# A change to a kernel

A Trainium2 kernel in raw Bass. Each change is traced through the code before it is run; then its result is given, and at the end why.

## The inputs

From the reference program:

~~~python
D_MODEL = 2048
BATCH = 1
SEQ = 128
DEPTH = 2
DEC_BATCH = 1
DEC_SEQ = 128
PAST_LEN = 128
GRID_W = 64
N_MIXERS = 2
NA_HEADS = 16
NA_HEAD_DIM = D_MODEL // NA_HEADS
NA_WIN_ROWS = 8
NA_WIN_COLS = 16
GLA_HEADS = 4
GLA_KEY_DIM = D_MODEL // 2
GLA_VAL_DIM = D_MODEL
GLA_DK = GLA_KEY_DIM // GLA_HEADS
GLA_DV = GLA_VAL_DIM // GLA_HEADS
GLA_GATE_RANK = 16
GLA_GATE_NORM = 16.0
GLA_CHUNK = 64
D_FF = 4 * D_MODEL
ROPE_THETA = 10000.0
EPS = 1e-6
ATTN_Q_BLOCK = 128
N_NA_LAYERS = (DEPTH + 1) // 2
N_GLA_LAYERS = DEPTH // 2
NEG_INF = -1e30
kernel_name = 'hybrid_natten_gla_diffusion_step'
_drawn_inputs = setup_inputs
def setup_inputs(seed: int = 0) -> dict:
    key = jax.random.key(seed)
    ks = jax.random.split(key, 24)
    nrm = lambda k, shape, s: jax.random.normal(k, shape, jnp.float32) * s
    d = D_MODEL
    return {
        'x_prompt': nrm(ks[0], (BATCH, SEQ, d), 1.0),
        'x_sample': nrm(ks[1], (DEC_BATCH, DEC_SEQ, d), 1.0),
        'cache_na_k': nrm(ks[2], (DEC_BATCH, N_NA_LAYERS, NA_HEADS, PAST_LEN, NA_HEAD_DIM), 1.0),
        'cache_na_v': nrm(ks[3], (DEC_BATCH, N_NA_LAYERS, NA_HEADS, PAST_LEN, NA_HEAD_DIM), 1.0),
        'state_gla': nrm(ks[4], (DEC_BATCH, N_GLA_LAYERS, 2, GLA_HEADS, GLA_DK, GLA_DV), 1.0),
        'c': nrm(ks[5], (DEC_BATCH, d), 1.0),
        'c_ctx': nrm(ks[6], (d,), 1.0),
        'w_ada': nrm(ks[7], (DEPTH, d, 6 * d), 0.5 * d ** -0.5),
        'b_ada': nrm(ks[8], (DEPTH, 6 * d), 0.01),
        'norm_g': 1.0 + nrm(ks[9], (DEPTH, 4, d), 0.01),
        'w_qkv_na': nrm(ks[10], (N_NA_LAYERS, d, 3 * d), d ** -0.5),
        'w_o_na': nrm(ks[11], (N_NA_LAYERS, d, d), d ** -0.5),
        'rpb_na': nrm(ks[12], (N_NA_LAYERS, NA_HEADS, 2 * NA_WIN_ROWS - 1, 2 * NA_WIN_COLS - 1), 0.1),
        'w_qkvg_gla': nrm(ks[13], (N_GLA_LAYERS, d, 2 * GLA_KEY_DIM + 2 * GLA_VAL_DIM), d ** -0.5),
        'w_a1_gla': nrm(ks[14], (N_GLA_LAYERS, 2, d, GLA_GATE_RANK), d ** -0.5),
        'w_a2_gla': nrm(ks[15], (N_GLA_LAYERS, 2, GLA_GATE_RANK, GLA_KEY_DIM), GLA_GATE_RANK ** -0.5),
        'b_a_gla': nrm(ks[16], (N_GLA_LAYERS, 2, GLA_KEY_DIM), 0.1),
        'g_head_gla': 1.0 + nrm(ks[17], (N_GLA_LAYERS, GLA_DV), 0.01),
        'w_o_gla': nrm(ks[18], (N_GLA_LAYERS, GLA_VAL_DIM, d), GLA_VAL_DIM ** -0.5),
        'w1_mlp': nrm(ks[19], (DEPTH, d, D_FF), d ** -0.5),
        'w2_mlp': nrm(ks[20], (DEPTH, D_FF, d), D_FF ** -0.5),
    }
def setup_inputs(seed=0):
    import zlib
    import numpy as np
    out = dict(_drawn_inputs(seed))
    spreads = {}
    factors = {'state_gla': 15.741,
     'norm_g': 3.66,
     'rpb_na': 4.019,
     'g_head_gla': 64.0,
     'cache_na_k': 8.0,
     'cache_na_v': 8.0}
    for name, (base, spread) in spreads.items():
        noise = np.random.default_rng([zlib.crc32(name.encode()), seed]).standard_normal(out[name].shape)
        drawn = base * np.exp(spread * noise) if base else spread * noise
        out[name] = __import__('jax').numpy.asarray(drawn.astype(out[name].dtype))
    for name, factor in factors.items():
        out[name] = (out[name] * factor).astype(out[name].dtype)
    return out
~~~

## The kernel

This version passes the check below. Parts that the changes do not touch are left out, as marked.

~~~python
import concourse.bass as bass
from concourse import mybir
from contextlib import ExitStack
import numpy as np
P = 128
D = 2048
KC = D // P
TOK = 128
T2 = 2 * TOK
FF = 4 * D
HID_GROUPS = FF // D
ADA = 6 * D
UNIT_ROWS = 1024
UKC = UNIT_ROWS // P
UC = 256
# ... lines 16 to 23 left out
DK = 256
DV = 512
KEY = GLA_H * DK
CHUNK = 64
# ... lines 28 to 33 left out
ADA_BLOCKS = ADA // P
# ... lines 35 to 47 left out
    after = [s > t, s < t]
# ... lines 49 to 58 left out
def build_program(nc, x_prompt, x_sample, cache_na_k, cache_na_v, state_gla, c, c_ctx, w_ada, b_ada, norm_g,
# ... lines 60 to 70 left out
    with ctx:
# ... lines 72 to 89 left out
        CB = sb("CB", [P, 2048])
# ... lines 91 to 99 left out
        WINM = sb("WINM", [P, P])
# ... lines 101 to 108 left out
        YN = D // YC
# ... lines 110 to 128 left out
        FG = FC // P
# ... lines 130 to 139 left out
        M_MLP0 = M_WO0 + D // UC
        MLP_SLABS = 2 * HID_GROUPS * D // UC
        M_QKV1 = M_MLP0 + MLP_SLABS
# ... lines 143 to 145 left out
        NB = D // UC // 2
        A_QKV0 = 2 * D // UC
        QU = 4
        NA_UNITS = M_WO0 - M_REST
# ... lines 150 to 158 stand in the diff
        QV = FROM0 + QUADS0
        QS = QV + 1
        FROM1 = QS + 1
        A_QKV1 = A_MLP0 + HID_GROUPS * PU + 1
        A_WO1 = A_QKV1
        A_MLP1 = A_WO1 + 3
        A_END = 2 * ADA // UC
        BETWEEN = {0: A_MLP0 - 1, 1: A_QKV1 - 1, 2: A_MLP1 - 1}
        QUAD_UNITS = [A_WO0] + [A_MLP0 + SKIP0 + GU * g + PU for g in range(QUADS0)]
        QUAD_UNITS += [A_WO1 + SKIP, A_WO1 + SKIP + QU, A_MLP1 + SKIP_V, A_END - QU]
        assert A_MLP1 + SKIP_V + 2 * QU - 1 == A_END
# ... lines 170 to 189 left out
        mod_done = sem("mod_done")
        square_done = sem("square_done")
        hid_hi = sem("hid_hi")
        hid_done = sem("hid_done")
        h_ready = sem("h_ready")
        squared, crossed = sem("squared"), sem("crossed")
# ... lines 196 to 201 stand in the diff
        sumsq = sem("sumsq")
        std_ready = sem("std_ready")
        x_ready = sem("x_ready")
        xn_ready = sem("xn_ready")
# ... lines 206 to 210 left out
        ROWS_TB = psum[5]
# ... lines 212 to 217 left out
        GAIN_ROW = WINM[0:2 * KC, :]
# ... lines 219 to 222 left out
        gain_rows = nc.dram_tensor("gain_rows", [4, 2, D], f32, kind="Internal").ap()
        EVAC_INCS = (2, 2, 3, 1)
        gain_ready, gain_turned, gain_row = sem("gain_ready"), sem("gain_turned"), sem("gain_row")
        gain_stored, gain_in, y_gained = sem("gain_stored"), [sem(f"gain_in{n}") for n in range(YN)], sem("y_gained")
        diag_ready = sem("diag_ready")
# ... lines 228 to 234 stand in the diff
        FLUSHES = [(A_QKV0, 32, A_WO0, 0), (32, 40, 40 - SKIP0, FROM0), (40, 64, 64 - SKIP0 - 2 * QU, FROM0 + 2),
                   (64, 80, A_WO1, QS), (80, 88, 88 - SKIP_V, FROM1), (88, A_END, A_MLP1, FROM1 + QUADS1)]
        FLUSH_AT = {(0, 0): 0, (0, 3): 1, (1, 0): 2, (2, 0): 3, (2, 3): 4, (3, 0): 5}
        ROWS = CB[:, 512:1024]
        ROWSUM_T = CB[:, 1024:1024 + P]
        QROW, QROW_V = CB[:, 1152:1152 + UC], CB[:, 1792:1792 + UC]
        PICKS, PICKS_V = CB[:, 1408:1472], SCR[:, 2 * S4 + 3840:2 * S4 + 3904]
        QUADS_VB, QUADS_SB = psum[7], psum[4]
        XF = X[:, :, :].rearrange("p b n -> p (b n)")
        QN = QU * UC
        QACC = [XF[:, D + QN * b:D + QN * b + QN] for b in range(2)]
        QTILE = [XF[:, QN * q:QN * q + QN] for q in range(2)]
        x_park = nc.dram_tensor("x_park", [P, 2, D], f32, kind="Internal").ap()
        quad_in = [sem(f"quad_in{q}") for q in range(2)]
        quad_step, quad_summed = sem("quad_step"), sem("quad_summed")
# ... lines 250 to 255 stand in the diff
        x_parked, x_back, pick_ready = [sem("x_parked0"), sem("x_parked1")], sem("x_back"), sem("pick_ready")
        NORM_OF = ((0, 0, 1, 2), (1, 0, 3, 5), (2, 1, 1, 2), (3, 1, 3, 5))
        def rows_stored(a):
            return a * 32 - A_QKV0 * 32
# ... lines 260 to 263 left out
        def output_base(m):
            return m + 4 * NB * (HID_GROUPS - 1) + 2 * NB
        def evacuated(m0, n, b):
            return m0 * 2 + (4 + 2 * sum(EVAC_INCS[:n]) + EVAC_INCS[n] * (b + 1))
# ... lines 268 to 309 left out
        def attention_tensor(pe, unit, feature_body, token_body, ada_rows):
# ... lines 311 to 355 left out
            def between(r):
                h, before = HEAD_AT.get(r), PROBS_AT.get(r)
                def point(q):
                    if q == 0 and before is not None:
                        turn_probs(before)
                    if q == 1:
                        if h is not None:
# ... lines 363 to 368 left out
                    if q == 2:
                        if h is not None:
                            cache_scores(h)
                        if before is not None:
# ... lines 373 to 394 left out
        def attention_scalar(act, split_hi, ada_row, store_row):
# ... lines 396 to 424 left out
            for r in range(SLABS):
                m, s = M_REST + r + 1, (M_REST + r + 1) % 2
                h, before = HEAD_AT.get(r), PROBS_AT.get(r)
                if before is not None:
                    turned_probs(before)
                heads = (TAIL, TAIL + 1) if r == LAST else () if h is None else (h,)
# ... lines 431 to 441 left out
                if before is not None and before % 4 == 3:
# ... lines 443 to 447 left out
        def attention_vector(dve, split_lo, evacuate, halves, quad_tile):
# ... lines 449 to 470 left out
            def evacuate_slab(r):
# ... lines 472 to 474 left out
                elif kind == "K":
                    how = lambda bank, b: halves(KR[j % 2][:, b, :], bank[:, :])
                else:
                    how = lambda bank, b: halves(OQ[:, 2 * j + b, :], bank[:, :])
                evacuate(M_REST + r, (M_REST + r) % 2, how)
            for r in range(SLABS):
                m, s = M_REST + r + 1, (M_REST + r + 1) % 2
                h, before = HEAD_AT.get(r), PROBS_AT.get(r)
                if r:
                    evacuate_slab(r - 1)
                    done = PROBS_AT.get(r - 1)
                    if done is not None and done % 4 == 3:
                        o_lo(done // 4)
                if 1 <= r <= KC:
                    quad_tile(0, r - 1, QUAD_SLOT[r - 1], (r - 1) // 2)
                split_lo(m, s, (0,))
                heads = (TAIL, TAIL + 1) if r == LAST else () if h is None else (h,)
                for x in heads:
                    maxima(x)
                if before is not None:
# ... lines 495 to 566 left out
        R_QK, R_ITEM, R_G = D // UC, D // UC + 2, 2 * D // UC
# ... lines 568 to 574 left out
        def gate_evacuated(g):
            if g >= GATES_WIDE:
                return slab_evacuated(R_G + g)
            return 4 + 2 * (M_QKV1 + R_G) + 2 * sum(GATE_INCS[:g // 2 + 1])
# ... lines 579 to 590 left out
        def gla_tensor(pe, unit, wide_unit, body, quad_rows):
# ... lines 592 to 604 left out
            def turns(n):
# ... lines 606 to 608 left out
                else:
                    pe.wait_ge(mod_done, 3)
# ... lines 611 to 633 left out
            def inner(n):
# ... lines 635 to 637 left out
                for d in range(2):
                    for j in range(2):
                        at = DK * d + P * j
                        mm(ATT_B[:, P * d:P * d + P], KDEC[:, at:at + P], QDEC[:, at:at + P], start=(j == 0),
                           stop=(j == 1))
                for d in range(2):
                    keys = slice(CHUNK * d, CHUNK * d + CHUNK)
                    q = CHUNK * (1 - d)
                    for j in range(2):
                        at = DK * d + P * j + q
                        end = mm(ATT_B[keys, P * d + q:P * d + q + CHUNK], KENDF[:, d, j, :], QDEC[:, at:at + CHUNK],
                                 start=(j == 0), stop=(j == 1))
                end.then_inc(sem("gla_att"), 1)
            def final_state(i, x):
# ... lines 652 to 654 left out
                elif i:
                    pe.wait_ge(gla_saved, 2 * i)
                else:
                    pe.wait_ge(quad_row, QV + 2)
# ... lines 659 to 674 left out
            def turn_out(h):
# ... lines 676 to 678 left out
                else:
                    pe.wait_ge(gla_saved, ITEMS)
                    pe.wait_ge(quad_row, QS + 2)
                for k in range(4 * h, 4 * h + 4):
                    bank = OUT_TB[2 * (h % 2) + (k % 4) // 2]
                    for s in range(2):
                        at = T2 * (k % 2) + TOK * s
                        end = turn(bank[:, at:at + TOK], VG[:, s, P * k:P * k + P], IDENT)
                end.then_inc(sem("gla_out_turned"), 1)
            def between(r):
                n = r - R_ITEM
                i, t = n // 2, n % 2
                def point(p):
                    if n == -1 and p == 1:
                        gates(0)
                    if n == -1 and p == 3:
                        quad_rows(QV, 3, QUADS_VB, PICKS_V)
                    if n == ITEMS and p == 1:
                        outer(n - 1)
                    if n == ITEMS and p == 2:
                        pe.wait_ge(sem("gla_exps"), ITEMS)
                        quad_rows(QS, 3, QUADS_SB, PICKS_V)
# ... lines 701 to 710 left out
                    if p == 1:
                        if t:
                            final_state(i, 2)
                        elif n:
# ... lines 715 to 727 left out
            for i in range(GLA_H):
                first = R_QK + 2 * i
                pe.wait_ge(bank_free, evacuated(M_QKV1 + R_QK, i - 2, 1) if i > 1 else (M_QKV1 + R_QK) * 2 + 2)
                points = [between(first), between(first + 1)]
# ... lines 732 to 735 left out
            for i in range(len(GATE_INCS)):
                first = R_G + 2 * i
                pe.wait_ge(bank_free, (M_QKV1 + R_G) * 2 + 2 + 2 * i)
                points = [between(first), between(first + 1)]
# ... lines 740 to 746 left out
        def gla_scalar(act, split_hi, quad_store):
# ... lines 748 to 791 left out
            for r in range(R_QK, 3 * D // UC):
# ... lines 793 to 797 left out
                if n == 0:
                    quad_store(QV, QUAD_UNITS[QV], QUADS_VB, QROW_V)
                if 0 <= n < ITEMS:
# ... lines 801 to 804 left out
                    elif n:
# ... lines 806 to 813 left out
                if n == ITEMS:
# ... lines 815 to 817 left out
                    quad_store(QS, QUAD_UNITS[QS], QUADS_SB, QROW_V)
# ... lines 819 to 828 left out
        def gla_vector(dve, link, split_lo, evacuate, value_tile, scan_tile):
# ... lines 830 to 835 left out
            def gate(n):
# ... lines 837 to 839 left out
                for d in range(2):
                    at = CHUNK - 1 + d
                    end = nc.vector.tensor_copy(
                        decay[:, d, :, 1 - d],
                        QDEC[:, DK * d:DK * d + DK].rearrange("p (j t) -> p j t", j=2)[:, :, at])
# ... lines 845 to 964 left out
        def gla_pool(pool, value_quad, quad_load, return_x):
            tt = nc.gpsimd.tensor_tensor
            linked = [0]
            def link(ins):
                linked[0] += 1
# ... lines 970 to 975 stand in the diff
                pool.dma_start(W2A[32 * d:32 * d + RANK, :], w_a2_gla[0, d]).then_inc(sem("gla_in"), 16)
                pool.dma_start(W2A[32 * d + RANK:32 * d + RANK + 1, :], b_a_gla[0, d:d + 1]).then_inc(
                    sem("gla_in"), 16)
            pool.wait_ge(x_ready, 16)
# ... lines 980 to 995 left out
            def rotate(i):
                pool.wait_ge(bank_free, slab_evacuated(R_QK + 2 * i + 1))
                for x in range(2):
                    pairs = QKB[i % 2][:, x, 1, :].rearrange("p (h x n) -> p h x n", h=2, x=2)
                    x1, x2 = pairs[:, :, 0, :], pairs[:, :, 1, :]
                    tt(ROT[0], x2, SIN, ALU.mult)
                    link(tt(ROT[1], x1, SIN, ALU.mult))
                    tt(x1, x1, COS, ALU.mult)
                    link(tt(x2, x2, COS, ALU.mult))
                    tt(x1, x1, ROT[0], ALU.subtract)
                    link(tt(x2, x2, ROT[1], ALU.add))
# ... lines 1007 to 1030 left out
        def _(sp):
# ... lines 1032 to 1039 left out
            def load_ada(a, layer, col, halves=range(2)):
                for u in halves:
                    sp.wait_ge(ada0_used if u == 0 else ada_done, a + 1)
                    src = w_ada[layer, u * UNIT_ROWS:(u + 1) * UNIT_ROWS, ds(col, UC)] \
                        .rearrange("(c p) n -> p c n", p=P)
                    sp.dma_start(ADW[:, u, :].rearrange("p (c n) -> p c n", c=UKC), src).then_inc(ada_in[u], 16)
            def stream(m, bodies, w, row, ada, a=0, layer=0, a_first=0):
                with sp.Fori(0, bodies) as i:
                    for s in range(2):
                        load_slab(i * 2 + (m + s), w, row, i * (2 * UC) + s * UC)
                        if s < ada:
                            load_ada(i * ada + (a + s), layer, i * (ada * UC) + (a + s - a_first) * UC)
# ... lines 1052 to 1105 left out
            load_ada(A_QKV0, 0, A_QKV0 * UC)
            for r in range(1, SLABS):
                load_slab(M_REST + r, wq0, 0, na_column(*ORDER[r]), 2 if r == 1 else 1)
                load_ada(A_QKV0 + r, 0, (A_QKV0 + r) * UC)
            def plan_ada(plan, first, layer, skip):
                def ada(halves):
                    if plan:
                        load_ada(first + plan[0], layer, (first + plan[0] + skip) * UC - layer * ADA, halves)
# ... lines 1114 to 1126 stand in the diff
                        if s == 1:
                            unit_ada(i, 0)
                for n in range(YN):
# ... lines 1130 to 1136 stand in the diff
                mlp_group(g, 0, M_MLP0, A_MLP0, 1)
            mlp_group(HID_GROUPS - 1, 0, M_MLP0, A_MLP0, 1, True)
            wq1 = w_qkvg_gla[0]
            for n in range(YN):
# ... lines 1141 to 1153 left out
            with sp.Fori(len(GATE_INCS), NB) as i:
# ... lines 1155 to 1159 left out
            with sp.Fori(0, HID_GROUPS) as g:
                mlp_group(g, 1, M_MLP1, None, 1)
# ... lines 1162 to 1167 left out
        def _(pe):
# ... lines 1169 to 1174 left out
            def unit(m, s, u, passes, quarter=None, between=None):
# ... lines 1176 to 1180 left out
                if quarter:
                    for part in range(2):
                        quarter(2 * u + part)
                        for number, body in enumerate(passes):
                            if part == 0 and number and number == low_from:
                                pe.wait_ge(lo_done, m * 2 + u + 3)
                            for b in range(2):
# ... lines 1188 to 1194 left out
                                elif number == low_from and part and b:
                                    end.then_inc(unit0_used, 1)
                    return
                for b in range(2):
# ... lines 1199 to 1201 left out
                    for number, body in enumerate(passes):
                        if b == 0 and number and number == low_from:
                            pe.wait_ge(lo_done, m * 2 + u + 3)
                        for k in range(UKC):
                            first, last = u == 0 and k == 0, u == 1 and k == UKC - 1
                            end = body(bank, hi, lo, b, UKC * u + k, k, first, last)
                    if u == 1:
                        end.then_inc(block_done, 1)
                    elif b == 1:
# ... lines 1211 to 1213 left out
            def features_out(act):
                def high(bank, hi, lo, b, kc, k, first, last):
                    return mm(bank[:, 0:2 * T2], hi[:, k, P * b:P * b + P], act[:, kc, 0:2 * T2], start=first, stop=False)
                def low(bank, hi, lo, b, kc, k, first, last):
                    return mm(bank[:, 0:T2], lo[:, k, P * b:P * b + P], act[:, kc, 0:T2], start=False, stop=last)
                return high, low
            def tokens_out(act):
                def body(bank, hi, lo, b, kc, k, first, last):
                    xh = act[:, kc, TOK * b:TOK * b + TOK]
                    xl = act[:, kc, T2 + TOK * b:T2 + TOK * b + TOK]
                    mm(bank[:, 0:UC], xh, hi[:, k, :], start=first, stop=False)
# ... lines 1225 to 1240 left out
            def quad_rows(q, times, bank=ROWS_TB, picks=PICKS):
                pe.wait_ge(quad_step, q * KC + (KC + 1))
                pe.wait_ge(quad_row, q + 1)
                pe.wait_ge(pick_ready, 2 * times)
                for b in range(2):
                    for j in range(QU):
                        end = mm(bank[32 * j:32 * j + 32, 0:UC], picks[:, 32 * b:32 * b + 32], QACC[b][:, UC * j:UC * j + UC],
                                 start=(b == 0), stop=(b == 1))
                end.then_inc(quad_summed, 1)
# ... lines 1250 to 1253 left out
            def step(m, s, body, ada=None, filled=None, banks_read=None):
                for u in range(2):
                    unit(m, s, u, body, filled)
                    if ada is not None and u == 0:
# ... lines 1258 to 1260 left out
            def stream(m, bodies, body, ada, a=0, filled=None, start=0, banks_read=None):
                with pe.Fori(start, bodies) as i:
# ... lines 1263 to 1282 left out
            def out_unit(m0, n, x, act, banks=YB, after=None):
                pe.wait_ge(lo_done, m0 * 2 + (4 * n + x + 3))
                for b in range(2):
# ... lines 1286 to 1288 left out
                    elif b:
# ... lines 1290 to 1297 left out
            def out_slab(m0, n, act, waits, between, f=None, banks=YB):
                pe.wait_ge(bank_free, evacuated(m0, n - 2, 1) if n > 1 else m0 * 2 + 2)
                if f is not None and n == YN - 1:
                    last_slab(m0, act, waits, between, f)
                    return
                for x in range(4):
                    waits(x)
                    out_unit(m0, n, x, act, banks)
                    if f is not None and n == 1 and x == 0:
                        turn_gain(m0, f)
                    between(n, x)
                    if f is not None and n == 0 and x == 2:
# ... lines 1310 to 1329 left out
            def planned_ada(first, plan):
                def between(n, x):
                    if first is not None and x == 2 and plan[n]:
                        ada_rows(first + plan[n][0])
# ... lines 1334 to 1380 left out
            def first_select(t):
# ... lines 1382 to 1384 left out
                at = 2 * FG * (t % 2)
                for b in range(FG):
                    end = mm(FIRST_SELB[:, at + 2 * b:at + 2 * b + 2], FIRST_ROW[t % 2][:, P * b:P * b + P], SEL,
                             start=True, stop=True)
                end.then_inc(first_sel, 1)
            def first_unit(q):
# ... lines 1391 to 1394 left out
                for b in range(2):
                    bank = psum[2 * v + b][:, :]
                    for k in range(FG):
                        kc = FG * j + k
                        xh, xl = (HM[:, kc, at:at + TOK] for at in (TOK * b, T2 + TOK * b))
# ... lines 1400 to 1424 left out
            def na_between(n, x):
# ... lines 1426 to 1428 left out
                if n == 0 and x == 1:
                    pe.wait_ge(bank_free, M_WO0 * 2 + 4)
                    quad_rows(0, 1, QUAD0_BANK)
# ... lines 1432 to 1434 left out
            def mlp(layer, m, a, f, first, groups, quads=None):
                with pe.Fori(first, groups) as g:
                    mlp_group(g, layer, m, a, f, None, quads)
            def mlp_group(g, layer, m, a, f, norm=None, quads=None):
                with pe.Fori(0, NB) as i:
                    for s in range(2):
                        slab = g * (4 * NB) + i * 2 + (m + s)
                        ada = g * PU + i + a if s == 1 and a is not None else None
# ... lines 1443 to 1456 stand in the diff
                    modulated(2)()
                planned_ada(A_QKV1, PLAN_V)(n, x)
                if n == 0 and x == 2:
                    gla_low_rank_tensor(pe)
            for n in range(YN):
                out_slab(M_QKV1, n, FULL(HM), filled(3), value_ada, None, WIDE)
            turn_out = gla_tensor(pe, unit, out_unit, tokens_out(HM), quad_rows)
# ... lines 1464 to 1474 left out
            mlp(1, M_MLP1, None, 5, 0, QUADS1, FROM1)
            mlp(1, M_MLP1, None, 5, QUADS1, HID_GROUPS - 1)
            mlp_group(HID_GROUPS - 1, 1, M_MLP1, None, 5, 3)
        @block.scalar
        def _(act):
# ... lines 1480 to 1501 left out
            def ada_row(a, first=False, bank=ROWB):
                act.wait_ge(ada_done, a + 2)
                if not first:
# ... lines 1505 to 1511 left out
            def quad_store(q, unit, bank=ROWS_TB, row=QROW):
                act.wait_ge(quad_summed, q + 2)
                act.wait_ge(quad_out, q * (16 * QU) + 16)
                actv(row, bank[:, 0:UC], ACT.Copy).then_inc(quad_row, 1)
                act.wait_ge(quad_row, q + 2)
                for j in range(QU):
                    act.dma_start(mod_rows[ds(unit + j, 1)].rearrange("o h b j n -> (o b j) h n"),
                                  row[32 * j:32 * j + 8, :].rearrange("p (h n) -> p h n", h=2)).then_inc(quad_out, 16)
            def fetch_rows(i):
                first, end, stored, quads = FLUSHES[i]
                act.wait_ge(row_out, rows_stored(stored))
                if quads:
                    act.wait_ge(quad_out, quads * (16 * QU) + 16)
                if i:
                    act.wait_ge(rows_summed, i)
                act.dma_start(ROWS[0:4 * (end - first), :],
                              mod_rows[first:end].rearrange("a h b j n -> (a h b) (j n)")).then_inc(rows_in, 16)
# ... lines 1529 to 1533 left out
            def step(m, s, ada=None, hidden=None, prefetch=True):
                if prefetch:
                    split_hi(m + 1, 1 - s)
                if ada is not None:
                    ada_row(ada[0])
                if hidden is not None:
                    round_hidden(*hidden)
                if ada is not None:
                    store_row(*ada)
            def square(x, f, n, b):
                at = SQUARED[x, f, n, b]
                row = {"x": XX, "y": YY, "g": GG2}[x]
                junk = JUNK if f < 0 else YJUNK[f]
                if at > 2:
                    act.wait_ge(squared, at - 2)
# ... lines 1549 to 1552 left out
                elif x == "y":
# ... lines 1554 to 1557 left out
                actv(junk[:, at % 2, :], src, ACT.Square, accum_out=ACC[:, row, b, n:n + 1]).then_inc(squared, 1)
# ... lines 1559 to 1562 left out
            def more_squares(f, parts):
                if f is not None and f < 3:
                    for x, n in parts:
                        for b in range(2):
                            square(x, f, int(n), b)
# ... lines 1568 to 1572 left out
            def out_slab(m0, n, ada=(), f=None, last=False, keys=0, early=False):
                m = m0 + 2 * n
                if n == 0 and f is not None:
# ... lines 1576 to 1578 left out
                    fetch_rows(FLUSH_AT[f, n])
                if f is not None and n:
                    out_squares(m0, f, n - 1)
                for a, at in ada if early else ():
                    ada_row(a)
# ... lines 1584 to 1589 stand in the diff
                if not last:
                    split_hi(m + 2, 0, range(2), keys)
# ... lines 1592 to 1599 stand in the diff
                        square("x", -1, n, b)
                norm_std(0, STD, SUMS[:, XX, :])
            def norm_std(r, std, sums):
                act.wait_ge(sumsq, r + 1)
                actv(std, sums, ACT.Sqrt, bias=EPSC[:, :], scale=1.0 / D).then_inc(std_ready, 1)
# ... lines 1605 to 1608 left out
            def modulate(f, shift, g):
                act.wait_ge(prompt_turned, 4 * f + g + 1)
                bank = PROMPT_TB[g % 2]
                for k in range(4 * g, 4 * g + 4):
                    at = P * (k % 4)
                    end = actv(SQ[:, k, 0:TOK], bank[:, at:at + P], ACT.Identity, bias=MODT[:, shift + k, 0:1],
                               scale=GAIN[:, k, 0:1])
                end.then_inc(mod_x, 1)
            def finish_stage(m0, f, layer=0, j=0):
# ... lines 1618 to 1628 left out
                if f < 3:
                    ada_row(BETWEEN[f], False, BETWEEN_ROWB)
                    modulate(f + 1, shift, 2)
                    store_row(BETWEEN[f], BETWEEN[f] + (SKIP0, SKIP, SKIP_V)[f])
# ... lines 1633 to 1662 left out
            act.sem_inc(quad_row, 1)
            act.sem_inc(quad_out, 16)
# ... lines 1665 to 1693 left out
            for n in range(YN):
                out_slab(M_WO0, n, tuple((A_WO0 + at, A_WO0 + SKIP0 + at) for at in PLAN_WO0[n]), 0)
            finish_stage(M_WO0, 0, 0, 3)
            def mlp(layer, m, a, quads, units):
# ... lines 1698 to 1704 stand in the diff
                    for s in range(2):
                        slab = g * (4 * NB) + i * 2 + (m + s)
                        ada = (g * PU + i + a, g * GU + i + (a + SKIP0)) if s == 1 and a is not None else None
                        step(slab, s, ada, (g * KC + i * 4 + (layer * HID_GROUPS * KC + 2 * s), i, s))
                if quad is not None:
                    quad_store(*quad)
                m0 = g * (4 * NB) + (m + 2 * NB)
                f = 2 * layer + 1 if complete else None
                for n in range(YN):
                    out_slab(m0, n, out_units(g, n, a), f, last and n == YN - 1)
                if complete:
                    finish_stage(m0, f, 1, 0)
            mlp(0, M_MLP0, A_MLP0, FROM0, GU)
            for n in range(YN):
                out_slab(M_QKV1, n, tuple((A_QKV1 + at, A_QKV1 + SKIP + at) for at in PLAN_V[n]), None, False, 1 if n == YN - 1 else 0)
            gla_scalar(act, split_hi, quad_store)
            for n in range(YN):
                out_slab(M_WO1, n, tuple((A_WO1 + at, A_WO1 + SKIP_V + at) for at in PLAN_WO[n]), 2, early=n == 0)
            finish_stage(M_WO1, 2, 1, 3)
            mlp(1, M_MLP1, None, FROM1, QU - 1)
        @block.vector
        def _(dve):
# ... lines 1727 to 1753 left out
            def sum_rows(i):
                rows = 4 * (FLUSHES[i][1] - FLUSHES[i][0])
                dve.wait_ge(rows_in, 16 * (i + 1))
                nc.vector.reduce_sum(ROWSUM_T[0:rows, :], ROWS[0:rows, :].rearrange("p (j n) -> p n j", j=4),
                                     AX.X).then_inc(rows_summed, 1)
            def add_biases(i):
                first, end = 2 * FLUSHES[i][0], 2 * FLUSHES[i][1]
                dve.wait_ge(rows_turned, i + 1)
                tt(MODT[:, first:end, :], ROWS_TB[:, 0:2 * (end - first)].rearrange("p (k b) -> p k b", b=2),
                   BT[:, first:end].unsqueeze(2).broadcast_to([P, end - first, 2]), ALU.add).then_inc(mod_done, 1)
                dve.wait_ge(mod_done, i + 1)
# ... lines 1765 to 1768 left out
            def halves(dst, bank):
                return nc.vector.reduce_sum(dst, bank.rearrange("p (h t) -> p t h", h=2), AX.X)
            def to_blocks(dst, first):
                return lambda i, s: lambda bank, b: halves(
                    dst[:, ds(i * 4 + (first + 2 * s + b), 1), :].rearrange("p o t -> p (o t)"), bank)
# ... lines 1774 to 1776 left out
            def store_gain(f):
                dve.wait_ge(gain_turned, f + 1)
                ts(GAIN_ROW, GAIN_TB[0:2 * KC, 0:P], 1.0, None, ALU.mult).then_inc(gain_row, 1)
# ... lines 1780 to 1785 left out
            def cross(f, n, b):
                at = 8 * f + 2 * n + b + 1
                dve.wait_ge(y_gained, at)
                dve.wait_ge(x_back, 32 + 16 * f)
                if n:
                    dve.wait_ge(crossed, at - 2)
                nc.vector.scalar_tensor_tensor(XJUNK[f][:, b, :], gained(f, b, n), 1.0, X[:, b, YC * n:YC * n + YC], ALU.mult,
                                               ALU.mult, accum_out=ACC[:, XG, b, n:n + 1]).then_inc(crossed, 1)
            def quad_tile(q, k, slot, at):
                dve.wait_ge(quad_in[slot], q * (32 * PER_SLOT[slot]) + (at * 32 + 32))
                if isinstance(k, int) and k == 0:
                    dve.wait_ge(quad_summed, q + 1)
                    for b in range(2):
                        end = ts(QACC[b], QTILE[slot], CS[:, 0, b:b + 1], None, ALU.mult)
                else:
                    dve.wait_ge(quad_step, q * KC + (k + 1))
                    for b in range(2):
# ... lines 1803 to 1811 stand in the diff
            def scan_tile(k):
                quad_tile(QS, k, QUAD_SLOT[k], QUAD_SLOT[:k].count(QUAD_SLOT[k]))
            def value_slab(n):
                m = M_QKV1 + 2 * n
# ... lines 1816 to 1820 left out
                    if k >= 0:
                        value_tile(k)
                for b in range(2):
                    evacuate_out(m, n, b, False, VG, WIDE, b + 7)
# ... lines 1825 to 1835 stand in the diff
                        for x in (range(2) if n == 2 else (2,)):
                            for b in range(2):
# ... lines 1838 to 1850 stand in the diff
                for b in range(2):
                    evacuate_out(m, n, b, add, Y, YB, b + 7)
            def evacuate_out(m, n, b, add, dst, banks, ends):
                bank, y = banks[n % 2][b][:, :], dst[:, b, YC * n:YC * n + YC]
# ... lines 1855 to 1865 left out
            def gain(layer, norm, mod, plus):
                first = ADA_BLOCKS * layer + KC * mod
                ng = NGT[:, (4 * layer + norm) * KC:(4 * layer + norm + 1) * KC]
                link(ts(GAIN[:, :, :], MODT[:, first:first + KC, :], plus, None, ALU.add))
                link(tt(GAIN[:, :, :], GAIN[:, :, :],
                        ng.unsqueeze(2).broadcast_to([P, KC, 2]), ALU.mult))
            def gain_post(f, layer, norm, mod):
                gain(layer, norm, mod, 0.0)
# ... lines 1874 to 1906 left out
            def both_norms(f, m0, add, layer, norm, mod):
                flush = FLUSH_AT.get((f, YN - 1))
                stream_norm(m0, f, 0, add)
                if flush is not None:
                    add_biases(flush)
                gain(layer, norm, mod, 1.0)
# ... lines 1913 to 1921 left out
                for g in range(4):
# ... lines 1923 to 1926 left out
                    for k in range(4 * g, 4 * g + 4):
                        at = P * (k % 4)
                        end = ts(SQ[:, k, TOK:T2], bank[:, at:at + P], GAIN[:, k, 1:2], MODT[:, shift + k, 1:2],
# ... lines 1930 to 1964 left out
            def first_modt(t):
                j, shift = t // 2, t % 2
                first = (1 - shift) * KC + FG * j
                at = 2 * FG * (t % 2)
                dve.wait_ge(first_sel, t + 1)
                tt(MODT[:, first:first + FG, :], FIRST_SELB[:, at:at + 2 * FG].rearrange("p (b s) -> p b s", b=FG),
                   BT[:, first:first + FG].unsqueeze(2).broadcast_to([P, FG, 2]), ALU.add).then_inc(first_mod, 1)
# ... lines 1972 to 2005 left out
            attention_vector(dve, split_lo, evacuate, halves, quad_tile)
# ... lines 2007 to 2010 left out
            for n in range(YN):
                out_slab(M_WO0, n, False, 0)
            both_norms(0, M_WO0, False, 0, 2, 4)
            def mlp(layer, m):
# ... lines 2015 to 2030 stand in the diff
                        hidden_body(g, i, layer, m, quad, (0, 1))
                    hidden_body(g, NB - 1, layer, m, quad, (0,))
# ... lines 2033 to 2046 stand in the diff
                        halves(RELU[:, b, :], MAIN[2 * s + b]).then_inc(bank_free, 1)
                    for b in range(2):
                        dve.wait_ge(bank_free, slab * 2 + b + 5)
                        nc.vector.scalar_tensor_tensor(RELU[:, b, :], RELU[:, b, :], 0.0, RELU[:, b, :], ALU.max,
                                                       ALU.mult).then_inc(square_done, 1)
                    for b in range(2):
                        dve.wait_ge(hid_hi, k + b + 1)
                        tt(hid[b][:, T2:2 * T2], RELU[:, b, :], hid[b][:, 0:T2].bitcast(f32),
                           ALU.subtract).then_inc(hid_done, 1)
            mlp(0, M_MLP0)
            both_norms(1, output_base(M_MLP0), True, 1, 0, 1)
# ... lines 2058 to 2065 left out
            mlp(1, M_MLP1)
# ... lines 2067 to 2073 left out
        def _(pool):
# ... lines 2075 to 2093 left out
                    pool.dma_start(BIAS[GRID_W * qr:GRID_W * qr + GRID_W, :, GRID_W * kr:GRID_W * kr + GRID_W],
                                   src).then_inc(sem("bias_in"), 16)
            pool.wait_ge(sem("bias_in"), 64)
            pool.wait_ge(sem("window_in"), 16)
            nc.gpsimd.tensor_tensor(BIAS, BIAS, WINM[:, :].unsqueeze(1).broadcast_to([P, NA_H, P]), ALU.add).then_inc(
# ... lines 2099 to 2110 stand in the diff
                    for b in range(2):
                        pool.dma_start(GAINY[f][:, b, cols], gain_rows[f, b:b + 1, cols].partition_broadcast(P)).then_inc(
                            gain_in[n], 16)
            def quad_load(q, k):
                slot, before = QUAD_SLOT[k], QUAD_BEFORE[k]
                if before is not None:
                    pool.wait_ge(quad_step, KC * q + before + 2)
                elif q:
                    pool.wait_ge(quad_step, KC * (q - 1) + KC - 2 + slot + 2)
                unit, end, edge = QUAD_UNITS[q], QUAD_UNITS[q] + QU, ADA // UC
                middle = edge if unit < edge < end else unit + QU // 2
                for first, last in ((unit, middle), (middle, end)):
                    at, col = (first - unit) * UC, first % edge * UC
                    n = (last - first) * UC
                    pool.dma_start(QTILE[slot][:, at:at + n],
                                   w_ada[first // edge, P * k:P * k + P, col:col + n]).then_inc(quad_in[slot], 16)
# ... lines 2127 to 2133 left out
            def return_x(quads):
                pool.wait_ge(quad_summed, quads + 1)
# ... lines 2136 to 2147 left out
                if b:
                    pool.wait_ge(lo_done, M_WO0 * 2 + (3 + 3))
                pool.dma_start(X[:, b, :], x[0]).then_inc(x_back, 16)
            load_gain(0)
# ... lines 2152 to 2160 stand in the diff
                    quad_load(QV, k)
            gla_pool(pool, value_quad, quad_load, return_x)
            pool.wait_ge(h_ready, 4 * 5)
            for b in range(2):
                pool.wait_ge(gla_final_out[b], 16 * 2 * GLA_H)
            load_gain(2)
            park_x(3, 6)
            for q in range(FROM1, FROM1 + QUADS1):
                for k in range(KC):
                    quad_load(q, k)
            return_x(FROM1 + QUADS1)
            load_gain(3)
# ... lines 2173 to 2196 left out
~~~

## The check

Each version is built for the chip and then run in the instruction-level simulator with its race detector on. The run must end, and the outputs must be finite and agree with the reference within bounds. A version can fail by a data race, a semaphore race, a deadlock, NaN or inf, wrong values, a read of memory that it has not written, or a refusal by the build. The simulator fills memory that was never written with NaN and refuses most reads of bytes that still belong to an earlier tile.

## Change 1, to the kernel above

~~~diff
--- before.py
+++ after.py
@@ -150,9 +150,9 @@
         A_WO0 = A_QKV0 + NA_UNITS
         SKIP0 = QU
         A_MLP0 = 5 * D // UC + 1 - SKIP0
-        PU = NB + 2
+        PU = NB + 1
         GU = PU + QU
-        QUADS0, QUADS1 = HID_GROUPS - 1, 2
+        QUADS0, QUADS1 = HID_GROUPS, 2
         SKIP = SKIP0 + QUADS0 * QU
         SKIP_V = SKIP + 2 * QU
         FROM0 = 1
@@ -196,6 +196,8 @@
         SQUARES = [("x", -1, n, b) for n in range(4) for b in range(2)]
         for f in range(4):
             parts = ("y0", "x0", "y1", "x1", "y2", "x2", "g0", "g1", "x3", "g2")
+            if f == 1:
+                parts = ("y0", "y1", "x0", "x1", "y2", "x2", "g0", "g1", "x3", "g2")
             SQUARES += [(x, f, int(n), b) for x, n in parts for b in range(2) if x == "y" or f < 3]
             SQUARES += [(x, f, 3, b) for b in range(2) for x in "yg" if x == "y" or f < 3]
         SQUARED = {key: number + 1 for number, key in enumerate(SQUARES)}
@@ -228,7 +230,7 @@
         prompt_turned, sample_turned = sem("prompt_turned"), sem("sample_turned")
         prompt_xn, sample_xn = sem("prompt_xn"), sem("sample_xn")
         PLAN_WO0, PLAN_WO, PLAN_V = ((0,), (1,), (), ()), ((0,), (1,), (), ()), ((), (), (), ())
-        PLAN_MLP = ((0,), (1,), (), ())
+        PLAN_MLP = ((0,), (), (), ())
         def out_units(g, n, a):
             return () if a is None else tuple((g * PU + (a + NB + at), g * GU + (a + SKIP0 + NB + at)) for at in PLAN_MLP[n])
         mod_rows = nc.dram_tensor("mod_rows", [2 * ADA // UC, 2, 2, 4, P], f32, kind="Internal").ap()
@@ -250,6 +252,9 @@
         quad_row, quad_out = sem("quad_row"), sem("quad_out")
         OUT_TILES = (3, 3, 3, 1)
         UP_TILES = KC - sum(OUT_TILES)
+        LAST_TILES = (4, 3, 0, 0)
+        LAST_UP = KC - sum(LAST_TILES)
+        assert LAST_UP == 2 * NB + 1
         QUAD_SLOT = [k % 2 for k in range(KC)]
         QUAD_BEFORE = [max((p for p in range(k) if QUAD_SLOT[p] == QUAD_SLOT[k]), default=None) for k in range(KC)]
         PER_SLOT = [QUAD_SLOT.count(s) for s in range(2)]
@@ -970,6 +975,7 @@
                 ins.then_inc(sem("pool_own"), 1)
                 pool.wait_ge(sem("pool_own"), linked[0])
             pool.wait_ge(hid_done, HID_GROUPS * KC + 2)
+            pool.wait_ge(quad_out, QV * (16 * QU) + 16)
             pool.dma_start(CB[:, 0:768], t_gla).then_inc(sem("gla_in"), 16)
             link(nc.gpsimd.memset(CB[0:64, 768:768 + KEY], 0.0))
             for d in range(2):
@@ -1114,13 +1120,13 @@
                 return ada
             def with_between(plan, n):
                 at = YN - 1 if plan[YN - 2] else YN - 2
-                return plan[n] + ((max(map(max, filter(None, plan))) + 1,) if n == at else ())
+                return plan[n] + ((sum(map(len, plan)),) if n == at else ())
             for n in range(YN):
                 load_out(M_WO0, n, w_o_na[0], 0, plan_ada(with_between(PLAN_WO0, n), A_WO0, 0, SKIP0))
             def mlp_group(g, layer, m, a, at, more=False):
-                def unit_ada(i, x, halves=range(2)):
+                def unit_ada(i, x, halves=range(2), skip=SKIP0):
                     if a is not None:
-                        load_ada(g * PU + i + (a + x), at, g * (GU * UC) + i * UC + ((a + x + SKIP0) * UC - at * ADA), halves)
+                        load_ada(g * PU + i + (a + x), at, g * (GU * UC) + i * UC + ((a + x + skip) * UC - at * ADA), halves)
                 with sp.Fori(0, NB) as i:
                     for s in range(2):
                         load_slab(g * (4 * NB) + i * 2 + (m + s), w1_mlp[layer], 0, g * D + i * (2 * UC) + s * UC)
@@ -1130,7 +1136,7 @@
                     plan = with_between(PLAN_MLP, n) if more else PLAN_MLP[n]
                     def ada(halves):
                         if plan:
-                            unit_ada(0, NB + plan[0], halves)
+                            unit_ada(0, NB + plan[0], halves, SKIP0 if NB + plan[0] < PU else SKIP0 + QU)
                     load_out(g * (4 * NB) + (m + 2 * NB), n, w2_mlp[layer], g * D, ada)
             mlp_group(0, 0, M_MLP0, A_MLP0, 0)
             with sp.Fori(1, HID_GROUPS - 1) as g:
@@ -1443,14 +1449,18 @@
                         step(slab, s, features_out(HM), ada, filled(f), modulated(2 * layer + 1))
                 def between(n, x):
                     planned_ada(None if a is None else g * PU + (a + NB), PLAN_MLP)(n, x)
-                    if quads is not None and n == YN - 1 and x == 3:
+                    if quads is not None and norm is None and n == YN - 1 and x == 3:
+                        quad_rows(g + quads, 2 * layer + 2)
+                    if quads is not None and norm is not None and n == 1 and x == 3:
+                        pe.wait_ge(mod_done, 3)
                         quad_rows(g + quads, 2 * layer + 2)
                 for n in range(YN):
                     out_slab(g * (4 * NB) + (m + 2 * NB), n, FULL(HID),
                              lambda x: pe.wait_ge(hid_done, g * KC + (layer * HID_GROUPS * KC + 4 * (x + 1) + 2)),
                              between, norm)
-            mlp(0, M_MLP0, A_MLP0, 2, 0, QUADS0, FROM0)
-            mlp_group(HID_GROUPS - 1, 0, M_MLP0, A_MLP0, 2, 1)
+            mlp(0, M_MLP0, A_MLP0, 2, 0, HID_GROUPS - 1, FROM0)
+            mlp_group(HID_GROUPS - 1, 0, M_MLP0, A_MLP0, 2, 1, FROM0)
+            pe.wait_ge(quad_row, QV + 1)
             turn_rest(2, output_base(M_MLP0))
             def value_ada(n, x):
                 if n == 0 and x == 0:
@@ -1584,6 +1594,8 @@
                     store_row(a, at)
                 if n == 0 and f == 0:
                     quad_store(0, QUAD_UNITS[0], QUAD0_BANK)
+                if n == YN - 2 and f == 1:
+                    quad_store(QV - 1, QUAD_UNITS[QV - 1])
                 if f is not None and n == YN - 1:
                     more_squares(f, ("x2", "g0", "g1", "x3", "g2"))
                     return
@@ -1592,8 +1604,10 @@
                 for a, at in () if early else ada:
                     ada_row(a)
                     store_row(a, at)
-                if 0 < n < YN - 1:
+                if 0 < n < YN - 1 and f != 1:
                     more_squares(f, (("x0",), ("x1",))[n - 1])
+                if n == YN - 2 and f == 1:
+                    more_squares(f, ("x0", "x1"))
             def start_squares():
                 for n in range(YN):
                     for b in range(2):
@@ -1698,7 +1712,7 @@
                 mlp_group(0, layer, m, a)
                 with act.Fori(1, HID_GROUPS - 1) as g:
                     mlp_group(g, layer, m, a, (g + (quads - 1), g * units + (QUAD_UNITS[quads] - units)))
-                mlp_group(HID_GROUPS - 1, layer, m, a, (QV - 1, QUAD_UNITS[QV - 1]) if layer == 0 else None, True,
+                mlp_group(HID_GROUPS - 1, layer, m, a, (QV - 2, QUAD_UNITS[QV - 2]) if layer == 0 else None, True,
                           layer == 1)
             def mlp_group(g, layer, m, a, quad=None, complete=False, last=False):
                 with act.Fori(0, NB) as i:
@@ -1803,9 +1817,11 @@
                         scale = CS[:, ds(k, 1), b:b + 1].rearrange("p o n -> p (o n)")
                         end = nc.vector.scalar_tensor_tensor(QACC[b], QTILE[slot], scale, QACC[b], ALU.mult, ALU.add)
                 end.then_inc(quad_step, 1)
+            def out_tiles(q):
+                return LAST_TILES if isinstance(q, int) and q == QV - 1 else OUT_TILES
             def quad_out_tile(q, n, x):
                 if q is not None:
-                    k = UP_TILES + sum(OUT_TILES[:n]) + x
+                    k = KC - sum(out_tiles(q)[n:]) + x
                     quad_tile(q, k, QUAD_SLOT[k], QUAD_SLOT[:k].count(QUAD_SLOT[k]))
             def value_tile(k):
                 quad_tile(QV, k, QUAD_SLOT[k], QUAD_SLOT[:k].count(QUAD_SLOT[k]))
@@ -1825,11 +1841,12 @@
             def out_slab(m0, n, add, f=None, last=False, quad=None):
                 m = m0 + 2 * n
                 split_lo(m + 1, 1)
-                quad_out_tile(quad, n, 0)
+                if quad is not None and out_tiles(quad)[n]:
+                    quad_out_tile(quad, n, 0)
                 flush = FLUSH_AT.get((f, n))
                 if n == 1 and f is not None:
                     store_gain(f)
-                if flush is not None:
+                if flush is not None and n < YN - 1:
                     sum_rows(flush)
                 if f is not None:
                     if n >= 2:
@@ -1838,13 +1855,16 @@
                                 gain_y(f, x, b)
                     if n == 3 and f < 3:
                         for x in range(3):
+                            if x == 1 and flush is not None:
+                                sum_rows(flush)
                             for b in range(2):
                                 cross(f, x, b)
                     if n == YN - 1:
                         return
                 split_lo(m + 2, 0)
-                for x in range(1, OUT_TILES[n]):
-                    quad_out_tile(quad, n, x)
+                if quad is not None:
+                    for x in range(1, out_tiles(quad)[n]):
+                        quad_out_tile(quad, n, x)
                 if flush is not None:
                     add_biases(flush)
                     gain_post(*NORM_OF[f])
@@ -2015,16 +2035,21 @@
                 quads, first = ((QUADS0, FROM0), (QUADS1, FROM1))[layer]
                 dve.wait_ge(x_parked[1], 16 * (2 * layer + 1))
                 mlp_group(0, layer, m, False, first, False)
-                with dve.Fori(1, quads) as g:
+                with dve.Fori(1, min(quads, HID_GROUPS - 1)) as g:
                     mlp_group(g, layer, m, False, g + first)
                 if quads < HID_GROUPS - 1:
                     with dve.Fori(quads, HID_GROUPS - 1) as g:
                         mlp_group(g, layer, m)
-                mlp_group(HID_GROUPS - 1, layer, m, True)
+                mlp_group(HID_GROUPS - 1, layer, m, True, HID_GROUPS - 1 + first if quads == HID_GROUPS else None)
             def mlp_group(g, layer, m, complete=False, quad=None, add=True):
                 if quad is None:
                     with dve.Fori(0, NB) as i:
                         hidden_body(g, i, layer, m)
+                elif complete:
+                    hidden_body(g, 0, layer, m, quad, (0, 1), 1)
+                    with dve.Fori(1, NB) as i:
+                        hidden_body(g, i, layer, m, quad, (0, 1), 1)
+                    quad_tile(quad, LAST_UP - 1, (LAST_UP - 1) % 2, NB)
                 else:
                     hidden_body(g, 0, layer, m, quad, (1,))
                     with dve.Fori(1, NB - 1) as i:
@@ -2033,14 +2058,14 @@
                 for n in range(YN):
                     out_slab(g * (4 * NB) + (m + 2 * NB), n, add, 2 * layer + 1 if complete else None,
                              complete and layer and n == YN - 1, quad=quad)
-            def hidden_body(g, i, layer, m, quad=None, tiles=()):
+            def hidden_body(g, i, layer, m, quad=None, tiles=(), ahead=0):
                 for s in range(2):
                     slab = g * (4 * NB) + i * 2 + (m + s)
                     k = g * KC + i * 4 + (layer * HID_GROUPS * KC + 2 * s)
                     hid = [HID[:, ds(i * 4 + (2 * s + b), 1), :].rearrange("p o t -> p (o t)") for b in range(2)]
                     split_lo(slab + 1, 1 - s)
                     if s in tiles:
-                        quad_tile(quad, i * 2 + (s - 1), 1 - s, i + (s - 1))
+                        quad_tile(quad, i * 2 + (s - 1 + ahead), (1 + s + ahead) % 2, i + ((s + 1 + ahead) // 2 - 1))
                     for b in range(2):
                         dve.wait_ge(hid_done, k + b + 1)
                         dve.wait_ge(block_done, slab * 2 + b + 5)
@@ -2099,12 +2124,13 @@
                 sem("bias_ready"), 1)
             pool.wait_ge(sem("bias_ready"), 1)
             pool.dma_start(FLIP, t_window[:, P:2 * P]).then_inc(sem("flip_in"), 16)
-            def load_gain(f):
-                pool.wait_ge(gain_row, f + 1)
-                pool.dma_start(gain_rows[f].rearrange("b (k n) -> k b n", k=KC), GAIN_ROW).then_inc(gain_stored, 16)
-                pool.wait_ge(gain_stored, 16 * (f + 1))
+            def load_gain(f, parts=range(YN)):
+                if 0 in parts:
+                    pool.wait_ge(gain_row, f + 1)
+                    pool.dma_start(gain_rows[f].rearrange("b (k n) -> k b n", k=KC), GAIN_ROW).then_inc(gain_stored, 16)
+                    pool.wait_ge(gain_stored, 16 * (f + 1))
                 m0 = (M_WO0, output_base(M_MLP0), M_WO1, output_base(M_MLP1))[f]
-                for n in range(YN):
+                for n in parts:
                     if n >= 2:
                         pool.wait_ge(lo_done, m0 * 2 + (2 * 4 + 2 * (n - 2) + 1 + 3))
                     cols = slice(YC * n, YC * n + YC)
@@ -2152,9 +2178,11 @@
             park_x(1, 3)
             for q in range(FROM0, QV):
                 for k in range(KC):
+                    if q == QV - 1 and k == KC - 1:
+                        load_gain(1, (0, 1))
                     quad_load(q, k)
             return_x(QV)
-            load_gain(1)
+            load_gain(1, (2, 3))
             def value_quad():
                 park_x(2, 4, PICKS_V)
                 for k in range(KC):
~~~

### Trace

1. Hunks in order.
 - Constants: `PU` 6→5, `QUADS0` 3→4.
 - The f=1 order of `SQUARES`; `PLAN_MLP` to one unit.
 - `LAST_TILES`, `LAST_UP`.
 - A pool wait on `quad_out` before `CB` is reloaded.
 - SP: `with_between`, `unit_ada` skip.
 - PE: `quad_rows` for the last group, a `mod_done` wait, a `quad_row` wait before `turn_rest`.
 - ACT: a `quad_store` in f=1 at n=2, x squares delayed, `QV - 2`.
 - DVE: `out_tiles`, `sum_rows` moved, the last group's tiles, `ahead`.
 - Pool: `load_gain` split in two.

2. Do the column units still tile the range? NB=4, QU=4, `A_MLP0`=5·8+1−4=37, GU=9. `A_QKV1`=37+20+1=58, SKIP=4+16=20, SKIP_V=28, `A_MLP1`=61. The printed assertion gives 61+28+8−1=96=`A_END`. Single units in group g are 41+9g..45+9g and the quad is 46+9g..49+9g, so groups cover 41..76. The between unit has index 57, column 57+20=77. `QUAD_UNITS[5]`=58+20=78 and the next is 82. No gap and no overlap.

3. SP in the last group, g=3. At n=0, plan (0,) gives 4<5, skip 4: index 15+41=56, column 27+45=72. At n=2, `with_between` adds (1,), since the sum of lengths is 1: index 57, 5 is not below 5, skip 8, column 27+50=77. ACT stores 57 at 57+SKIP=77. Both sides agree. Group 0 has columns 41..45, below 48, so layer 0 is right; group 1 starts at 50, layer 1. The quad 46..49 crosses 48, and `quad_load` splits it at `edge`, always two DMAs, 32 per tile. For `PLAN_WO0` the sum, 2, equals the old max+1.

4. Are the flush thresholds stale? (40,64) needs index 51 stored (column 63 = 59+4), and the threshold is 64−4−8=52. It needs quads 46 and 55, which with quad 34 before them makes three, `FROM0+2`=3. Quad 64..67 lies outside. (64,80) needs quads 64, 73, 78, thus six (`QS`=6), and index 57, threshold 58. (80,88) has threshold 60 and seven quads. All hold.

5. DVE tiles of quad 4. With `ahead=1`, s=0 gives k=2i, slot 0, at i; s=1 gives k=2i+1, slot 3%2=1, at i+(3//2−1)=i. i=0..3 covers k=0..7, and k=0 has a Python int so it initialises `QACC`. Next comes k=8, slot 0, at 4: four earlier tiles in that slot, right. In the output slabs n=0 takes k=16−7=9..12 and n=1 takes 13..15. Sixteen in total. With `ahead=0`, s=1 gives slot 0, at i; s=0 gives k=2i−1, slot 1, at i−1, as before. `min(quads, 3)` runs groups 1 and 2; layer 1 passes None.

6. Can f=1, n=1 deadlock? The pool calls `load_gain(1, (0, 1))` before it loads k=15, and waits `gain_row`≥2. DVE at n=1 does tile 13, then `store_gain`, and only then tiles 14 and 15. Tile 13 is loaded already. `store_gain` waits `gain_turned`, which PE gives after n=1, x=0; that unit's low parts come from `split_lo(m + 2, 0)` at n=0. PE then runs x=1..3 and waits `quad_step`≥4·16+17=81, which tile 15 gives; the low parts for x=2,3 were issued by `split_lo(m + 1, 1)` at the start of n=1. The chain is acyclic.

7. Quad sequence. PE groups 0..2 do quads 1..3; the last does 4, at n=1, x=3. ACT stores 1 and 2 in the loop, 3 in the last group (`QV - 2`), 4 at n=2. `quad_rows(4)` needs `quad_row`≥5, which `quad_store(3)` gives (start 1, four stores). `quad_store(4)` needs `quad_summed`≥6, given at PE n=1, and ACT reaches it after the splits for PE n=1. ACT's units: g·9+46−9, so g=1 gives 46, right.

8. `ROWS_TB` (psum[5]). Could PE overwrite rows that DVE is still reading in `add_biases(2)`? `pe.wait_ge(mod_done, 3)` closes that. If `GAIN_TB` shares the bank, `store_gain` precedes tile 15 on DVE's FIFO, and PE waits for that tile. After the matmuls, ACT copies the bank; `pe.wait_ge(quad_row, QV + 1)`, 6, holds `turn_rest` until then. `last_slab` is left out; turns that need the norm would depend on the squares that ACT issues after the store.

9. X and the squares. Quad 4 keeps `QTILE`/`QACC` in X until `quad_summed` 6, after which `return_x(QV)` restores x. The list for f=1 is y0, y1, x0, x1, y2, ...; ACT emits y0 at n=1, y1 then x0, x1 at n=2, y2 then x2, g0, g1, x3, g2 at n=3. The numbering matches. The x squares come after n=2's `split_hi`, so PE is not starved. `cross` waits `x_back` 48 at n=3.

10. `load_gain` parts. `gain_y` at n=2 needs `gain_in[0]`, `[1]`, loaded early under the same `gain_row` gate as before; parts 2 and 3 follow `return_x` with their `lo_done` waits. Where `GAINY[1]` and `YJUNK[1]` lie is left out.

11. `CB` reload: the memset covers CB columns 768..1791, `QROW` among them. The wait `quad_out`≥5·64+16=336 means that quads 0..4 have landed. `quad_store(5)` itself waits for 336, so no later increments fill the count. Before this reload `PICKS` was last read before `quad_summed` 6, which `quad_store(4)` waited on.

12. `sum_rows` moved to after `cross(f, 0)` for (0,3) and (2,3). It still runs once, before `add_biases` in `both_norms`; `cross(f, 0)` needs `gain_y` from n=2 and x, not the row sums. f=1 flushes at n=0, outside the condition.

13. Forecast: nothing traced breaks. The riskiest new access is PE's write of psum[5] in the norm stage, with ACT's read after it; `mod_done` 3 and `quad_row` 6 close both sides. What remains is aliasing in left-out lines, which points to a race if anything.

Verdict before the run: it passes the check (chance of passing: 77 in 100).

### Result

The version passed the check. It also gave the right result on a Trainium2 chip.

## Why change 1 passed

A near version failed with a data race:

~~~text
RaceCondition: Single-core race (core 0)
WRITE(CB) without proper synchronization with prior op READ(CB) that updates quad_out to 288, but this WRITE only waited on quad_out >= 208. The prior op is SDMA packets on HWDGE queue of Activation (qActDynamicHW) engines 0,1,2,3,4,5,6,7 (#101 on engine 0).
Prior Instruction I-12312 : ACT DMACopy wait:S[quad_row]>=6 out=[dt.float32@mod_rows_set+149504:[[128, 8], [1024, 2], [1, 128]]] in=[dt.float32@CB_set+1152:[[2048, 8], [128, 2], [1, 128]]] queue=qActDynamicHW mode=Copy oob_is_err=True cce_op=AluOpType.bypass single_packet=False ant_dge_precooked=True  update:S[quad_out]+=16
[cut]
~~~

From that version to this one:

~~~diff
--- before.py
+++ after.py
@@ -976,4 +976,5 @@
                 pool.wait_ge(sem("pool_own"), linked[0])
             pool.wait_ge(hid_done, HID_GROUPS * KC + 2)
+            pool.wait_ge(quad_out, QV * (16 * QU) + 16)
             pool.dma_start(CB[:, 0:768], t_gla).then_inc(sem("gla_in"), 16)
             link(nc.gpsimd.memset(CB[0:64, 768:768 + KEY], 0.0))
~~~

The easiest break was the reload of `CB` for the GLA phase. `link(nc.gpsimd.memset(CB[0:64, 768:768 + KEY], 0.0))` zeroes columns 768 to 1791. `QROW`, columns 1152 to 1407, lies inside, and its rows 0 to 7 and 32 to 39 are among the cleared partitions.

The change adds a quad to the last layer-0 group, quad 4, and stores it in that group's output slabs: `if n == YN - 2 and f == 1:` issues `quad_store(QV - 1, ...)`. Its ACT DMAs read `QROW`. Pool already waited for `hid_done`, but that does not say those DMAs have finished.

The near version lacks only `pool.wait_ge(quad_out, QV * (16 * QU) + 16)`. Its message has a DMA reading CB column 1152, eight rows, waiting `quad_row` >= 6 and raising `quad_out` to 288. `quad_out` starts at 16 and each quad adds 64, so 272 ends quad 3 and 288 is quad 4's first DMA. The write was ordered only after 208, that is quads 0 to 2. The cut message does not show the writer; of the two writes printed right after the added wait, only the memset covers column 1152, since `t_gla` covers columns 0 to 767.

With QV = 5 the added wait is 336, all of quads 0 to 4. `quad_store(5)` itself waits for 336, so no later increment fills the count. The rule is the message's: an overwrite of bytes that another engine's DMA reads must be ordered after that DMA's completion, here by the wait on `quad_out`. The skill's DMA page agrees that only the full increment proves a DMA has finished.

The trace in hindsight. The forecast was right. One claim is too wide: step 2's "no overlap" fails at unit 92, which the quads starting at 89 and 92 share. That is the −1 in the assertion; it was so before the change and does no harm. Step 11 decided it: it saw that the memset covers `QROW`, recounted 5·64+16=336, and checked that `quad_store(5)` cannot fill the count. The near version confirms the danger. Step 13 ranked psum[5] as riskiest instead; no printed run tests that. Steps 8 and 10 left `last_slab` and the places of `GAINY[1]` and `YJUNK[1]` to lines left out; the simulator pass settles those for the checker, and the chip run gave the right result.

To carry over. When a change adds a later store from a staging buffer, find every later writer of those columns, on the engine that issues the store too, and check that it is ordered after the store's final DMA count, not only after the compute around it.
